# Two-layer decoder with convolution, differential attention and grouped mixture of experts

A Trainium2 kernel in raw Bass, and a series of changes to it. Each change is traced through the code, then its result is given.

The kernel runs a convolution layer and a differential attention layer, each followed by a routed set of 32 experts, over 512 tokens and 16 meta rows. Every engine has its own instruction stream, and explicit semaphores order the streams. Weights stream from the sync queue into a ring of six slots; `unit_used` frees a slot and `ring_landed` announces a load. Attention goes through 32 steps of a query tile and a head: the Pool pads the queries, the tensor engine writes two score halves into PSUM banks 0 to 3, the vector engine takes masked maxima, the scalar engine applies Exp, and the weights are then mixed, transposed through banks 4 and 5 and multiplied with `V` into banks 6 and 7. After each group of eight heads, `copy_o`, `norm_heads`, `root_heads`, `turn_o` and `take_o` normalise the group and transpose it into `actT`.

## The inputs

The reference program's inputs, by name, type and shape:

~~~text
x: float32 [1, 512, 1024]
meta_tokens: float32 [16, 1024]
a_norm: float32 [1, 1024]
a_w_in: float32 [1, 1024, 3072]
a_conv: float32 [1, 3, 1024]
a_w_out: float32 [1, 1024, 1024]
kv_norm: float32 [1024]
w_kv: float32 [1024, 2048]
b_norm: float32 [1, 1024]
b_w_q: float32 [1, 1024, 1024]
b_lambda: float32 [1, 4, 64]
b_subln: float32 [1, 128]
b_w_out: float32 [1, 1024, 1024]
ffn_norm: float32 [2, 1024]
r_group: float32 [2, 1024, 4]
r_group_b: float32 [2, 4]
r_expert: float32 [2, 1024, 32]
r_expert_b: float32 [2, 32]
e_gate: float32 [2, 32, 1024, 512]
e_up: float32 [2, 32, 1024, 512]
e_down: float32 [2, 32, 512, 1024]
final_norm: float32 [1024]
~~~

## The kernel

This version passes the check below. Parts that the changes do not touch are left out, as marked.

~~~python
import math
from contextlib import ExitStack
import concourse.bass as bass
from concourse import mybir
F32 = mybir.dt.float32
U32 = mybir.dt.uint32
I32 = mybir.dt.int32
ALU = mybir.AluOpType
ACT = mybir.ActivationFunctionType
AX = mybir.AxisListType.X
P = 128
D = 1024
KC = D // P
SEQ, META = 512, 16
NX = SEQ // P
LEN = SEQ + META
HALF = LEN // 2
W = 512
FE = 512
FC = FE // P
G, EPG = 4, 8
E = G * EPG
HD, NH = 64, 8
ROT = HD // 4
EPS = 1e-6
LAM_INIT = 0.8 - 0.6 * math.exp(-0.3)
C = 64
NBLK = -(-LEN // C)
SPREAD = 1024
EMPTY = 4 * SPREAD
DH = D // 2
MAXMORE = 16
MORE_STEPS = 2 * MAXMORE + 4
RING = 6
UNIT = KC * W
U_IN, U_AOUT, U_MOE0 = 0, 6, 8
U_KV = U_MOE0 + 3 * E
U_Q = U_KV + 4
U_BOUT = U_Q + 2
U_MOE1 = U_BOUT + 2
U_MOE = (U_MOE0, U_MOE1)
ORDER = (("down", "gate", "up"), ("gate", "up", "down"))
PAIRS = E // 2
CONST = {}
# ... lines 45 to 49 left out
NCONST = _at
def rows(t):
    return P if t < NX else META
def cols(t):
    return (META + t * P, META + (t + 1) * P) if t < NX else (0, META)
class Tally:
    def __init__(self, eng, sem):
        self.eng, self.sem, self.n = eng, sem, 0
    def order(self, ins):
        ins.then_inc(self.sem, 1)
        self.n += 1
        self.eng.wait_ge(self.sem, self.n)
def build(nc, x, meta_tokens, a_norm, a_w_in, a_conv, a_w_out, kv_norm, w_kv, b_norm, b_w_q, b_lambda, b_subln,
          b_w_out, ffn_norm, r_group, r_group_b, r_expert, r_expert_b, e_gate, e_up, e_down, final_norm, table, out):
    with ExitStack() as ctx:
        def sb(name, shape, dt=F32):
            return ctx.enter_context(nc.sbuf_tensor(name, shape, dt))
        def sem(name):
            return ctx.enter_context(nc.semaphore(name))
        hn_dram = [nc.dram_tensor(f"hn_rows{l}", [(LEN, SEQ)[l], D], F32).ap() for l in range(2)]
        y_dram = [nc.dram_tensor(f"expert_rows{l}", [2 * SPREAD, D], F32).ap() for l in range(2)]
        hn_halves = [a.rearrange("r (a n) -> (r a) n", a=2) for a in hn_dram]
        y_halves = [a.rearrange("r (a n) -> (r a) n", a=2) for a in y_dram]
        ring = sb("ring", [P, RING, UNIT])
        h = sb("h", [P, NX + 1, D])
        act17 = sb("act17", [P, KC * LEN])
        arena = sb("arena", [P, 2 * KC * LEN + (NX + 1) * D])
        nat = sb("nat", [P, 2, D])
        knat = sb("knat", [P, 2, W])
        const = sb("const", [P, NCONST])
        gain = sb("gain", [P, 5, KC])
        block_gain = sb("block_gain", [P, 2, KC])
        conv = sb("conv", [P, 3 * KC])
        wr = sb("wr", [P, 2, KC, G + E])
        rbias = sb("rbias", [P, 2, G + E])
        subln = sb("subln", [P, P])
        lam = sb("lam", [P, 8])
        ssq = sb("ssq", [P, 8])
        rstd = sb("rstd", [P, 8])
        gate = sb("gate", [P, 2, NX + 1])
        src_row = sb("src_row", [P, E], U32)
        dst_row = sb("dst_row", [P, E], U32)
        src_now = sb("src_now", [P, 2], U32)
        dst_now = sb("dst_now", [P, 2], U32)
        counted = sb("counted", [1, E])
        n_more = sb("n_more", [1, 2])
        n_more_i = sb("n_more_i", [1, 1], I32)
        more_i = sb("more_i", [1, 2, MAXMORE], I32)
        small = sb("small", [P, 64])
        rope = sb("rope", [P, 16 * ROT])
        actT = act17[:, :].rearrange("p (k n) -> p k n", k=KC)
        y_out = act17[:, 0:2 * DH].rearrange("p (b n) -> p b n", b=2)
        xT = act17[:, 1024:2048].rearrange("p (b n) -> p b n", b=2)
# ... lines 103 to 119 left out
        V = arena[:, KC * LEN:KC * LEN + 5 * D].rearrange("p (t n) -> p t n", n=D)
# ... lines 121 to 144 left out
        def cst(name, r=P):
            a, n = CONST[name]
            return const[0:r, a:a + n]
        ident = cst("ident")
        ps = ctx.enter_context(nc.psum_tensor("ps", [P, 8, W], F32))
# ... lines 150 to 203 left out
        N_PARAM = 17
        def tiles_of(layer):
            return NX + 1 if layer == 0 else NX
        JOBS = ([("k", f, t) for f in range(2) for t in range(NX + 1)]
                + [("v", f, t) for f in range(2) for t in range(NX + 1)]
                + [("q", f, t) for f in range(2) for t in range(NX)])
        ROT_JOBS = [p for p, j in enumerate(JOBS) if j[0] != "v"]
        STEPS = [(i, hh) for i in range(NX) for hh in range(NH)]
        def keys(i):
            return META + P * (i + 1)
        def score_view(n):
            i = STEPS[n][0]
            if i < NX - 1:
                return ps[:, 2 * (n % 2):2 * (n % 2) + 2, 0:keys(i)]
            return flat[:, 0:4 * W].rearrange("p (c n) -> p c n", c=2)[:, :, 0:keys(i)]
        def landed(eng, n):
            eng.wait_ge(ring_landed[n % RING], 16 * (n // RING + 1))
        def expert_unit(layer, q, u, part):
            n = U_MOE[layer] + 3 * u + ORDER[layer].index(part)
            return n % RING, 16 * (n // RING + 1) + 16 * q
        def bcast(ap, n, at):
            return ap.unsqueeze(at).to_broadcast([*ap.shape[:at], n, *ap.shape[at:]])
        def load_more(eng, layer):
            eng.wait_ge(more_known, layer + 1)
            return eng.value_load(n_more_i[0:1, 0:1], min_val=0, max_val=MAXMORE)
        @block.sync
        def _(sp):
            free_at = {}
            def unit(n, src, **k):
                if n >= RING:
                    sp.wait_ge(unit_used, free_at[n % RING])
                free_at[n % RING] = n + 1
                sp.dma_start(ring[:, n % RING, :].rearrange("p (k n) -> p k n", **k), src).then_inc(ring_landed[n % RING], 16)
# ... lines 237 to 243 left out
            for f in range(2):
                for s, part in enumerate((1, 2, 0)):
                    unit(U_IN + 3 * f + s, w_in[:, :, part * D + f * W:part * D + (f + 1) * W], k=KC)
            w_o = a_w_out[0].rearrange("(k p) n -> p k n", p=P)
            for f in range(2):
                unit(U_AOUT + f, w_o[:, :, f * W:(f + 1) * W], k=KC)
            def expert_load(layer, part, ex, dst, landing):
                w = {"gate": e_gate, "up": e_up, "down": e_down}[part][layer, ex].rearrange("o a b -> (o a) b")
                if part == "down":
                    sp.dma_start(dst.rearrange("p (k n) -> p k n", k=FC), w.rearrange("(f p) n -> p f n", p=P)).then_inc(landing, 16)
                else:
                    sp.dma_start(dst.rearrange("p (a m) -> p a m", a=2),
                                 w.rearrange("(a p c) n -> p a (c n)", a=2, c=KC // 2)).then_inc(landing, 16)
            def experts(layer):
                done = {"gate": 2, "up": 2, "down": 3}
                def pair(q, first):
                    for u in range(2):
                        for part in ORDER[layer] if first else ("gate", "up", "down"):
                            n = U_MOE[layer] + 3 * u + ORDER[layer].index(part)
                            if first:
                                sp.wait_ge(unit_used, free_at[n % RING])
                            else:
                                sp.wait_ge(unit_used, q * 6 + (U_MOE[layer] - 6 + 3 * u + done[part]))
                            expert_load(layer, part, bass.ds(q * 2 + u, 1), ring[:, n % RING, :], ring_landed[n % RING])
                            free_at[n % RING] = U_MOE[layer] + 3 * (E - 2 + u) + done[part]
                pair(0, True)
                with sp.Fori(1, PAIRS) as q:
                    pair(q, False)
                more = load_more(sp, layer)
                with sp.If(more > 0):
                    sp.wait_ge(more_steps[layer], MORE_STEPS)
                    with sp.Fori(0, more) as b:
                        ex = sp.value_load(more_i[0:1, 1, bass.ds(b, 1)], min_val=0, max_val=E - 1)
                        sp.wait_ge(more_down[layer], b + 1)
                        for j, part in enumerate(ORDER[1]):
                            expert_load(layer, part, bass.ds(ex, 1), more_w[:, j, :], more_w_landed[layer])
                sp.nop()
            experts(0)
# ... lines 282 to 290 left out
            experts(1)
            sp.wait_ge(o_ready, NX)
            sp.dma_start(final_gain, final_norm.partition_broadcast(P)).then_inc(final_landed, 16)
            for t in range(NX):
                sp.wait_ge(final_ready, t + 1)
# ... lines 296 to 299 left out
        def _(pool):
            def alone():
                pool.sem_inc(passed, 1)
            pool.wait_ge(param_landed, 16 * N_PARAM)
            for l in range(2):
                a = l * KC * (G + E)
                nc.gpsimd.tensor_copy(wr[:, l, :, 0:G], stage[:, a:a + KC * G].rearrange("p (k n) -> p k n", k=KC)).then_inc(params_ready, 1)
                nc.gpsimd.tensor_copy(wr[:, l, :, G:], stage[:, a + KC * G:a + KC * (G + E)].rearrange("p (k n) -> p k n", k=KC)).then_inc(params_ready, 1)
            def root_heads(i):
                pool.wait_ge(heads_meaned, i + 1)
                nc.gpsimd.tensor_tensor(small[:, 32:40], small[:, 24:32], cst("minus_half"), ALU.pow).then_inc(heads_rooted, 1)
                pool.wait_ge(heads_rooted, i + 1)
            def moe(layer):
                nt = tiles_of(layer)
                for t in range(nt):
                    pool.wait_ge(scaled, 5 * (1 + 2 * layer) + t + 1)
                    pool.dma_start(hn_dram[layer][t * P:t * P + rows(t), :], nat[0:rows(t), t % 2, :]).then_inc(hn_stored[layer][t % 2], 16)
                for b in range(2):
                    pool.wait_ge(hn_stored[layer][b], 16 * ((nt + 1 - b) // 2))
                pool.wait_ge(rows_ready, 2 * (layer + 1))
                def gather(b, column, n):
                    nc.gpsimd.tensor_copy(src_now[:, b:b + 1], src_row[:, bass.ds(column, 1)]).then_inc(index_set[layer], 1)
                    pool.wait_ge(index_set[layer], n + 1)
                    alone()
                    pool.indirect_dma_start(nat[:, b, 0:DH], None, hn_halves[layer], bass.IndirectOffsetOnAxis(src_now[:, b:b + 1], 0),
                                            bounds_check=2 * (LEN, SEQ)[layer] - 1, oob_is_err=False).then_inc(gathered[layer][b], 16)
                def pair(q, first, last):
                    for u in range(2):
                        n = q * 4 + 2 + 2 * u if not last else q * 4 + 2 + u
                        pool.wait_ge(y_ready, E * layer + q * 2 + u + 1)
                        if not first:
                            pool.wait_ge(scattered[layer][u], q * 16)
                        nc.gpsimd.tensor_copy(dst_now[:, u:u + 1], dst_row[:, bass.ds(q * 2 + u, 1)]).then_inc(index_set[layer], 1)
                        pool.wait_ge(index_set[layer], n + 1)
                        alone()
                        pool.indirect_dma_start(y_halves[layer], bass.IndirectOffsetOnAxis(dst_now[:, u:u + 1], 0), y_out[:, u, :], None,
                                                bounds_check=4 * SPREAD - 1, oob_is_err=False).then_inc(scattered[layer][u], 16)
                        if not last:
                            pool.wait_ge(x_turned, E * layer + q * 2 + u + 1)
                            gather(u, q * 2 + u + 2, n + 1)
                gather(0, 0, 0)
                gather(1, 1, 1)
                pair(0, True, False)
                with pool.Fori(1, PAIRS - 1) as q:
                    pair(q, False, False)
                pair(PAIRS - 1, False, True)
                for b in range(2):
                    pool.wait_ge(scattered[layer][b], 16 * PAIRS)
                more = load_more(pool, layer)
                with pool.If(more > 0):
                    pool.wait_ge(more_steps[layer], MORE_STEPS)
                    pool.wait_ge(more_rows[layer], 2)
                    with pool.Fori(0, more) as b:
                        column = pool.value_load(more_i[0:1, 0, bass.ds(b, 1)], min_val=0, max_val=(NBLK - 1) * E - 1)
                        nc.gpsimd.tensor_copy(src_now[:, 0:1], src_more[:, bass.ds(column, 1)]).then_inc(more_index[layer], 1)
                        nc.gpsimd.tensor_copy(dst_now[:, 0:1], dst_more[:, bass.ds(column, 1)]).then_inc(more_index[layer], 1)
                        pool.wait_ge(more_index[layer], b * 2 + 2)
                        alone()
                        pool.indirect_dma_start(nat[:, 0, 0:DH], None, hn_halves[layer], bass.IndirectOffsetOnAxis(src_now[:, 0:1], 0),
                                                bounds_check=2 * (LEN, SEQ)[layer] - 1, oob_is_err=False).then_inc(more_gathered[layer], 16)
                        pool.wait_ge(more_y[layer], b + 1)
                        alone()
                        pool.indirect_dma_start(y_halves[layer], bass.IndirectOffsetOnAxis(dst_now[:, 0:1], 0), y_out[:, 0, :], None,
                                                bounds_check=4 * SPREAD - 1, oob_is_err=False).then_inc(more_scattered[layer], 16)
                        pool.wait_ge(more_scattered[layer], b * 16 + 16)
                pool.nop()
                for t in range(nt):
                    if t >= 4:
                        pool.wait_ge(combined[layer], t - 3)
                    for k in range(2):
                        pool.dma_start(y_in[0:rows(t), t % 4, k, :], y_dram[layer][k * SPREAD + t * P:k * SPREAD + t * P + rows(t), :]
                                       ).then_inc(y_landed[layer][t % 4], 16)
            moe(0)
            nc.gpsimd.memset(V[:, NX, :], 0.0).then_inc(v_cleared, 1)
            pool.wait_ge(proj_done, len(JOBS))
            nc.gpsimd.memset(third[:, 4 * LEN:], 0.0).then_inc(pads_clear, 1)
            pool.wait_ge(pads_clear, 1)
            pool.wait_ge(rot_copied, len(ROT_JOBS))
            for n, (i, hh) in enumerate(STEPS):
                if n >= 2:
                    pool.wait_ge(scores_done, 2 * (n - 1))
                for c in range(2):
                    nc.gpsimd.tensor_copy(q_pad[c * HD:(c + 1) * HD, n % 2, c, :], actT[c * HD:(c + 1) * HD, hh, i * P:(i + 1) * P]
                                          ).then_inc(q_padded, 1)
                if n >= NH + 3 and n % NH == 3:
                    pool.wait_ge(q_padded, 2 * n + 2)
                    root_heads(n // NH - 1)
            pool.wait_ge(q_padded, 2 * len(STEPS))
            root_heads(NX - 1)
            moe(1)
        @block.scalar
        def _(act):
            step = Tally(act, act_step)
            for i, g in enumerate((ffn_norm[0], kv_norm, ffn_norm[1], b_norm[0])):
                act.dma_start(gain[:, 1 + i, :], g.rearrange("(p k) -> p k", k=KC)).then_inc(param_landed, 16)
            for l in range(2):
                act.dma_start(block_gain[:, l, :].rearrange("p (a c) -> p a c", a=2),
                              ffn_norm[l].rearrange("(a p c) -> p a c", a=2, c=KC // 2)).then_inc(param_landed, 16)
            for l in range(2):
                a = l * KC * (G + E)
                act.dma_start(stage[:, a:a + KC * G], r_group[l].rearrange("(p k) n -> p (k n)", k=KC)).then_inc(param_landed, 16)
                act.dma_start(stage[:, a + KC * G:a + KC * (G + E)], r_expert[l].rearrange("(p k) n -> p (k n)", k=KC)).then_inc(param_landed, 16)
                act.dma_start(rbias[:, l, 0:G], r_group_b[l].partition_broadcast(P)).then_inc(param_landed, 16)
                act.dma_start(rbias[:, l, G:], r_expert_b[l].partition_broadcast(P)).then_inc(param_landed, 16)
            act.dma_start(stage_conv, a_conv[0].rearrange("w (j p) -> (w j) p", p=P)).then_inc(param_landed, 16)
            act.dma_start(subln[:, :], b_subln[0].partition_broadcast(P)).then_inc(param_landed, 16)
            act.dma_start(stage_lam, b_lambda[0].rearrange("a b -> (a b)").partition_broadcast(P)).then_inc(param_landed, 16)
            def root_mean_square(phase, t):
                r = rows(t)
                step.order(nc.scalar.activation(nat[0:r, t % 2, :], h[0:r, t, :], ACT.Square, scale=1.0 / math.sqrt(D),
                                                accum_out=ssq[0:r, t:t + 1]))
                nc.scalar.activation(ssq[0:r, t:t + 1], ssq[0:r, t:t + 1], ACT.Sqrt, bias=cst("eps", r)).then_inc(squared, 1)
            def norm_tile(phase, t):
                r = rows(t)
                if t >= 2:
# ... lines 415 to 430 left out
            def moe(layer):
                for t in range(tiles_of(layer)):
                    act.wait_ge(mixed, (NX + 1) * layer + t + 1)
                    norm_tile(1 + 2 * layer, t)
                for k in range(2):
                    act.wait_ge(shifted, 2 * layer + k + 1)
                    e_view = (cand[:, 0:tiles_of(layer), 0:G], rv[:, 3, 0:tiles_of(layer)])[k]
                    nc.scalar.activation(e_view, e_view, ACT.Exp).then_inc(exped, 1)
                def pair(q, first):
                    for u in range(2):
                        base = U_MOE[layer] + 3 * u
                        act.wait_ge(unit_used, q * 6 + base + 2)
                        nc.scalar.activation(silu[:, u, :], ps[:, 2 + u, 0:FE // 2], ACT.Silu).then_inc(silu_ready, 1)
                        act.wait_ge(hidden_turned, E * layer + q * 2 + u + 1)
                        nc.scalar.copy(hT[:, u, :], ps[:, 4 + u, 0:FE // 2]).then_inc(hT_ready, 1)
                        act.wait_ge(unit_used, q * 6 + base + 3)
                        if not first:
                            act.wait_ge(scattered[layer][u], q * 16)
                        nc.scalar.copy(y_out[:, u, :], ps[:, 6 + u, :]).then_inc(y_ready, 1)
                pair(0, True)
                with act.Fori(1, PAIRS) as q:
                    pair(q, False)
                more = load_more(act, layer)
                with act.If(more > 0):
                    act.wait_ge(scattered[layer][0], 16 * PAIRS)
                    with act.Fori(0, more) as b:
                        act.wait_ge(more_up[layer], b + 1)
                        nc.scalar.activation(silu[:, 0, :], ps[:, 2, 0:FE // 2], ACT.Silu).then_inc(more_silu[layer], 1)
                        act.wait_ge(more_h_turned[layer], b + 1)
                        nc.scalar.copy(hT[:, 0, :], ps[:, 4, 0:FE // 2]).then_inc(more_hT[layer], 1)
                        act.wait_ge(more_down[layer], b + 2)
                        nc.scalar.copy(y_out[:, 0, :], ps[:, 6, :]).then_inc(more_y[layer], 1)
                act.nop()
# ... lines 464 to 470 left out
            for p, (kind, f, t) in enumerate(JOBS):
# ... lines 472 to 482 left out
                nc.scalar.copy(dst, ps[0:r, 4 + p % 4, :]).then_inc(proj_copied, 1)
            def copy_aT(n):
                i = STEPS[n][0]
                act.wait_ge(a_turned, n + 1)
                if n >= 2:
                    act.wait_ge(av_done, n - 1)
                else:
                    act.wait_ge(pads_clear, 1)
                nc.scalar.copy(probT[:, n % 2, 0:(i + 1) * P], flat[:, 4 * W:4 * W + (i + 1) * P]).then_inc(aT_copied, 1)
                nc.scalar.copy(probT[0:META, n % 2, 4 * P:5 * P], flat[0:META, 5 * W:5 * W + P]).then_inc(aT_copied, 1)
            def copy_o(i):
                act.wait_ge(av_done, NH * (i + 1))
                if i >= 2:
                    act.wait_ge(o_turned, i - 1)
                nc.scalar.copy(nat[:, i % 2, :], flat[:, 6 * W:8 * W]).then_inc(o_copied, 1)
                act.wait_ge(o_copied, i + 1)
                if i == 0:
                    act.wait_ge(rot_turned, len(ROT_JOBS))
                if i >= 1:
                    act.wait_ge(o_ready, i)
                nc.scalar.activation(square, nat[:, i % 2, :], ACT.Square).then_inc(o_squared, 1)
            for n, (i, hh) in enumerate(STEPS):
                if n >= NH + 2 and n % NH == 2:
                    copy_o(n // NH - 1)
                if n >= 2:
                    act.wait_ge(a_turned, n - 1)
                s = score_view(n)
                for c in range(2):
                    act.wait_ge(max_ready, 2 * n + c + 1)
                    nc.scalar.activation(prob[:, n % 2, c, 0:keys(i)], s[:, c, :], ACT.Exp, bias=small[:, 4 + 2 * (n % 2) + c:5 + 2 * (n % 2) + c],
                                         scale=HD ** -0.5, accum_out=small[:, 8 + 2 * (n % 2) + c:9 + 2 * (n % 2) + c]).then_inc(exp_done, 1)
                if n >= 1:
                    copy_aT(n - 1)
            copy_aT(len(STEPS) - 1)
            copy_o(NX - 1)
            moe(1)
            for t in range(NX):
                act.wait_ge(combined[1], t + 1)
                if t >= 2:
                    act.wait_ge(stored[t % 2], 16 * (t // 2))
                root_mean_square(4, t)
        @block.tensor
        def _(pe):
            mm = nc.tensor.matmul
            def turn(phase, t, free):
# ... lines 528 to 531 left out
                for k in range(KC):
                    last = nc.tensor.transpose(flat[:, k * P:k * P + r], nat[0:r, t % 2, k:D:KC], ident[0:r, 0:r])
                last.then_inc(turned[phase], 1)
            pe.wait_ge(const_landed, 32)
            for t in range(NX + 1):
                turn(0, t, lambda t: t)
            pe.wait_ge(param_landed, 16 * N_PARAM)
            nc.tensor.transpose(ps[:, 2, 0:3 * KC], stage_conv, ident[0:3 * KC, 0:3 * KC]).then_inc(conv_turned, 1)
            pe.wait_ge(turned_out[0], NX + 1)
# ... lines 541 to 591 left out
            def turn_block(b):
                pe.sem_inc(passed, 1)
                for c in range(KC // 2):
                    last = nc.tensor.transpose(ps[:, b, c * P:(c + 1) * P], nat[:, b, c:DH:KC // 2], ident)
                return last
            def turn_hidden(b):
                pe.sem_inc(passed, 1)
                for c in range(2):
                    last = nc.tensor.transpose(ps[:, 4 + b, c * P:(c + 1) * P], hidden[:, b, c * P:(c + 1) * P], ident)
                return last
            def down(b, w):
                for f in range(FC):
                    a, c = divmod(f, 2)
# ... lines 605 to 614 left out
            def moe(layer, src, col):
# ... lines 616 to 637 left out
                table_rows(0, nt).then_inc(tabled, 1)
                def pair(q, first, last_pair):
                    for u in range(2):
                        (gs, gv), (us, uv), (ds, dv) = (expert_unit(layer, q, u, part) for part in ("gate", "up", "down"))
                        pe.wait_ge(ring_landed[gs], gv)
                        pe.wait_ge(ring_landed[us], uv)
                        pe.wait_ge(xT_ready, E * layer + q * 2 + u + 1)
                        gate_up(u, ring[:, gs:us + 1, :]).then_inc(unit_used, 2)
                        if not (last_pair and u == 1):
                            pe.wait_ge(gathered[layer][1 - u], q * 16 + 16 * (1 + u))
                            turn_block(1 - u).then_inc(x_turned, 1)
                        pe.wait_ge(hidden_ready, E * layer + q * 2 + u + 1)
                        turn_hidden(u).then_inc(hidden_turned, 1)
                        pe.wait_ge(ring_landed[ds], dv)
                        if not first:
                            pe.wait_ge(y_ready, E * layer + q * 2 + u - 1)
                        pe.wait_ge(hT_ready, E * layer + q * 2 + u + 1)
                        down(u, ring[:, ds, :]).then_inc(unit_used, 1)
                pe.wait_ge(gathered[layer][0], 16)
                turn_block(0).then_inc(x_turned, 1)
# ... lines 658 to 662 left out
                with pe.If(more > 0):
# ... lines 664 to 668 left out
                    with pe.Fori(0, more) as b:
# ... lines 670 to 676 left out
                        pe.wait_ge(more_hT[layer], b + 1)
                        down(0, more_w[:, 2, :]).then_inc(more_down[layer], 1)
                pe.nop()
            moe(0, actT2, lambda t: cols(t)[0])
# ... lines 681 to 698 left out
            def turn_rot(n):
# ... lines 700 to 706 left out
                last.then_inc(rot_turned, 1)
            turn(2, 0, None)
            turn(2, 1, lambda t: 2 * t)
            nrot = 0
            for p in range(len(JOBS)):
                project(p)
                if p + 2 <= NX:
                    turn(2, p + 2, lambda t: 2 * t)
                while p >= NX - 1 and nrot < len(ROT_JOBS) and ROT_JOBS[nrot] <= p - 1:
                    turn_rot(nrot)
                    nrot += 1
            while nrot < len(ROT_JOBS):
                turn_rot(nrot)
                nrot += 1
            def scores(n):
                i, hh = STEPS[n]
                s = score_view(n)
                pe.wait_ge(q_padded, 2 * n + 2)
                for c in range(2):
                    if i == NX - 1:
                        pe.wait_ge(exp_done, 2 * n - 1 + c)
                    elif n >= 2 and c == 0:
                        pe.wait_ge(exp_done, 2 * (n - 1))
                    q = q_pad[:, n % 2, c, :]
                    for a in range(0, keys(i), W):
                        b = min(a + W, keys(i))
                        last = mm(s[:, c, a:b], q, kT[:, hh, a:b], start=True, stop=True)
                    last.then_inc(scores_done, 1)
            def turn_a(n):
                i = STEPS[n][0]
                pe.wait_ge(a_ready, n + 1)
                if n >= 1:
                    pe.wait_ge(aT_copied, 2 * n)
                for j in range(i + 1):
                    nc.tensor.transpose(flat[:, 4 * W + j * P:4 * W + (j + 1) * P], prob[:, n % 2, 0, META + j * P:META + (j + 1) * P], ident)
                nc.tensor.transpose(ps[:, 5, 0:P], prob[:, n % 2, 0, 0:P], ident).then_inc(a_turned, 1)
            def weigh(n):
                i, hh = STEPS[n]
                pe.wait_ge(aT_copied, 2 * n + 2)
                if hh == 0 and i >= 1:
                    pe.wait_ge(o_copied, i)
                o = flat[:, 6 * W + hh * P:6 * W + (hh + 1) * P]
                mm(o, probT[:, n % 2, 4 * P:5 * P], V[:, NX, hh * P:(hh + 1) * P], start=True, stop=False)
                for j in range(i + 1):
                    last = mm(o, probT[:, n % 2, j * P:(j + 1) * P], V[:, j, hh * P:(hh + 1) * P], start=False, stop=(j == i))
                last.then_inc(av_done, 1)
            def turn_o(i):
                pe.wait_ge(o_ready, i + 1)
                for k in range(KC):
                    last = nc.tensor.transpose(flat[:, 4 * W + k * P:4 * W + (k + 1) * P], nat[:, i % 2, k * P:(k + 1) * P], ident)
                last.then_inc(o_turned, 1)
            pe.wait_ge(rot_copied, len(ROT_JOBS))
            pe.wait_ge(proj_copied, len(JOBS))
            last_n = len(STEPS) - 1
            for n in range(len(STEPS) + 2):
                if n <= last_n:
                    scores(n)
                if n >= 2:
                    weigh(n - 2)
                if n >= NH + 5 and n % NH == 5:
                    turn_o(n // NH - 1)
                    pe.wait_ge(oT_copied, n // NH)
                if 1 <= n <= last_n + 1:
                    turn_a(n - 1)
            turn_o(NX - 1)
            pe.wait_ge(oT_copied, NX)
            pe.wait_ge(o_copied, NX)
            moe(1, actT, lambda t: t * P)
        @block.vector
        def _(dve):
            v = nc.vector
            step = Tally(dve, dve_step)
            order = step.order
            def rstd_tile(phase, t):
                r = rows(t)
                dve.wait_ge(squared, 5 * phase + t + 1)
                v.reciprocal(rstd[0:r, t:t + 1], ssq[0:r, t:t + 1]).then_inc(rstd_ready, 1)
            def gained(dst, t, g):
                r = rows(t)
                return v.tensor_tensor(dst, flat[:, 0:KC * P].rearrange("p (k n) -> p k n", k=KC)[:, :, 0:r],
                                       bcast(gain[:, g, :], r, 2), ALU.mult)
            dve.wait_ge(const_landed, 32)
            for t in range(NX + 1):
                rstd_tile(0, t)
                dve.wait_ge(turned[0], t + 1)
                gained(actT[:, :, cols(t)[0]:cols(t)[1]], t, 0).then_inc(turned_out[0], 1)
            dve.wait_ge(conv_turned, 1)
            v.tensor_copy(conv[:, :], ps[:, 2, 0:3 * KC]).then_inc(conv_ready, 1)
            dve.wait_ge(param_landed, 16 * N_PARAM)
            lp = stage_lam.rearrange("p (a b d) -> p a b d", a=2, b=2)
            order(v.tensor_tensor(lp[:, :, 0, :], lp[:, :, 0, :], lp[:, :, 1, :], ALU.mult))
            v.tensor_reduce(lam[:, 0:2], lp[:, :, 0, :], AX, ALU.add).then_inc(lam_ready, 1)
            order(v.tensor_scalar(subln[:, :], subln[:, :], 1.0 - LAM_INIT, None, ALU.mult))
            order(v.memset(cu[:, 0:2], 0.0))
            dve.wait_ge(conv_ready, 1)
            halves = lambda ap: ap.rearrange("p (a n) -> p a n", a=2)
            for j in range(KC):
# ... lines 804 to 815 left out
                dve.wait_ge(b_taken, j + 1)
            def first_max(vals, n, width, top, index, onehot):
                tmp = work[:, 0:n, 0:width]
                iota = bcast(cst("iota")[:, 0:width], n, 1)
# ... lines 820 to 824 left out
            def moe(layer):
                nt = tiles_of(layer)
                ph = 1 + 2 * layer
                def add_tile(t):
                    r, b = rows(t), 4 + 2 * (t % 2)
                    dve.wait_ge(out_done, (NX + 1) * layer + t + 1)
                    v.tensor_tensor(h[0:r, t, :], h[0:r, t, :], flat[0:r, b * W:(b + 2) * W], ALU.add).then_inc(mixed, 1)
                def norm_rest(t):
                    rstd_tile(ph, t)
                    dve.wait_ge(turned[ph], t + 1)
                    gained(actT[:, :, cols(t)[0]:cols(t)[1]], t, ph).then_inc(turned_out[ph], 1)
                for t in range(nt):
                    add_tile(t)
# ... lines 838 to 845 left out
                L = logit[:, 0:nt, :]
# ... lines 847 to 850 left out
                ex = cand[:, 0:nt, 0:G]
                v.tensor_tensor(ex, L[:, :, 0:G], bcast(gtop, G, 2), ALU.subtract).then_inc(shifted, 1)
                prod = work[:, 0:nt, :]
                order(v.tensor_tensor(prod.rearrange("p t (g e) -> p t g e", g=G), L[:, :, G:].rearrange("p t (g e) -> p t g e", g=G),
                                      bcast(ghot, EPG, 3), ALU.mult))
                sel = leg[:, 0:nt, :]
                order(v.tensor_reduce(sel, prod.rearrange("p t (g e) -> p t e g", g=G), AX, ALU.add))
                oh = hot[:, 0, 0:nt, :]
                first_max(sel, nt, EPG, v0, i0, oh)
                order(v.scalar_tensor_tensor(sel, oh, -3.0e38, sel, ALU.mult, ALU.add))
                first_max(sel, nt, EPG, v1, i1, oh)
                v.tensor_tensor(e1, v1, v0, ALU.subtract).then_inc(shifted, 1)
                eid = rv[:, 10:12, 0:nt]
                for k, ik in enumerate((i0, i1)):
                    order(v.scalar_tensor_tensor(eid[:, k, :], gidx, float(EPG), ik, ALU.mult, ALU.add))
                ch = chosen[:, 0:2 * nt, :]
                for k in range(2):
                    order(v.tensor_tensor(ch[:, k * nt:(k + 1) * nt, :], bcast(cst("iota"), nt, 1), bcast(eid[:, k, :], E, 2), ALU.is_equal))
                order(v.tensor_tensor(member[:, 0:nt, :], ch[:, 0:nt, :], ch[:, nt:2 * nt, :], ALU.add))
                if nt > NX:
                    order(v.tensor_scalar(member[:, NX, :], member[:, NX, :], cst("head"), None, ALU.mult))
                order(v.memset(member[:, nt, :], 0.0))
                order(v.memset(before[:, 0, :], 0.0))
                for t in range(nt):
                    order(v.tensor_tensor(before[:, t + 1, :], before[:, t, :], member[:, t, :], ALU.add))
                dve.sem_inc(members, 1)
                for k in range(2):
                    order(v.tensor_tensor(row_of[:, k * nt:(k + 1) * nt, :], ch[:, k * nt:(k + 1) * nt, :],
                                          bcast(cst("row")[:, 5 * k:5 * k + nt], E, 2), ALU.mult))
                    if nt > NX:
                        order(v.tensor_scalar(row_of[:, k * nt + NX, :], row_of[:, k * nt + NX, :], cst("head"), None, ALU.mult))
                dve.wait_ge(exped, 2 * layer + 1)
                order(v.tensor_reduce(psum_g, ex, AX, ALU.add))
                order(v.reciprocal(pg, psum_g))
                dve.wait_ge(exped, 2 * layer + 2)
                den = rv[:, 9, 0:nt]
                order(v.tensor_scalar(den, e1, 1.0, None, ALU.add))
                order(v.reciprocal(den, den))
                order(v.tensor_tensor(gate[:, 0, 0:nt], pg, den, ALU.mult))
                order(v.tensor_tensor(gate[:, 1, 0:nt], gate[:, 0, 0:nt], e1, ALU.mult))
                dve.wait_ge(ranked, layer + 1)
                rank = ps[:, 3, 0:nt * E].rearrange("p (t e) -> p t e", t=nt)
# ... lines 893 to 895 left out
                order(v.tensor_reduce(ranks, work[:, 0:2 * nt, :], AX, ALU.add))
                v.tensor_tensor(at_slot[:, 0:2 * nt, :], bcast(cst("slot"), 2 * nt, 1), bcast(ranks, C, 2), ALU.is_equal).then_inc(placed, 1)
                order(v.tensor_copy(counted[:, :], ps[0:1, 3, nt * E:(nt + 1) * E]))
                flags = spread.rearrange("p (b e) -> p b e", e=E)
# ... lines 900 to 917 left out
                def pair(q, last):
                    for u in range(2):
                        dve.wait_ge(silu_ready, E * layer + q * 2 + u + 1)
                        v.tensor_tensor(hidden[:, u, :], silu[:, u, :], ps[:, 2 + u, FE // 2:], ALU.mult).then_inc(hidden_ready, 1)
                        if not (last and u == 1):
                            dve.wait_ge(x_turned, E * layer + q * 2 + u + 2)
                            take_x(1 - u).then_inc(xT_ready, 1)
# ... lines 925 to 972 left out
            for t in range(NX + 1):
                combine(0, t)
                rstd_tile(2, t)
                dve.wait_ge(turned[2], t + 1)
                gained(actT[:, :, cols(t)[0]:cols(t)[1]], t, 2).then_inc(turned_out[2], 1)
                if t < NX:
                    gained(actT2[:, :, t * P:(t + 1) * P], t, 4).then_inc(turned_out[2], 1)
            def rotate(n):
# ... lines 981 to 986 left out
                X = knat[0:r, n % 2, :].rearrange("p (g d) -> p g d", d=HD)[:, :, 0:ROT]
                A = rope[0:r, 0:8 * ROT].rearrange("p (g d) -> p g d", g=8)
                B = rope[0:r, 8 * ROT:16 * ROT].rearrange("p (g d) -> p g d", g=8)
# ... lines 990 to 996 left out
            def take_rot(n):
                kind, f, t = JOBS[ROT_JOBS[n]]
                r = rows(t)
                dve.wait_ge(rot_turned, n + 1)
                dst, a = (kT, cols(t)[0]) if kind == "k" else (actT, t * P)
                src = ps[:, 2 + n % 2, :].rearrange("p (c n) -> p c n", c=4)[:, :, 0:r]
                v.tensor_copy(dst[:, 4 * f:4 * f + 4, a:a + r], src).then_inc(rot_copied, 1)
            for n in range(len(ROT_JOBS)):
                rotate(n)
                if n >= 1:
                    take_rot(n - 1)
            take_rot(len(ROT_JOBS) - 1)
            dve.wait_ge(lam_exp, 1)
            order(v.tensor_tensor(lam[:, 4:5], lam[:, 3:4], lam[:, 2:3], ALU.subtract))
            order(v.tensor_scalar(lam[:, 5:6], lam[:, 4:5], -LAM_INIT, None, ALU.add))
            def maxima(n):
                i = STEPS[n][0]
                s = score_view(n)
                for c0, c1 in ((0, 2),) if i < NX - 1 else ((0, 1), (1, 2)):
                    dve.wait_ge(scores_done, 2 * n + c1)
                    order(v.memset(s[0:HD, c0:c1, keys(i) - HD:keys(i)], -3.4028235e38))
                    if n:
                        dve.wait_ge(max_ready, 2 * n + c0)
                    order(v.tensor_reduce(small[:, c0:c1], s[:, c0:c1, :], AX, ALU.max))
                    o = 4 + 2 * (n % 2)
                    v.tensor_scalar(small[:, o + c0:o + c1], small[:, c0:c1], -HD ** -0.5, None, ALU.mult).then_inc(max_ready, c1 - c0)
            def difference(n):
                k = keys(STEPS[n][0])
                o = 8 + 2 * (n % 2)
                dve.wait_ge(exp_done, 2 * n + 2)
                if n:
                    dve.wait_ge(a_ready, n)
                order(v.reciprocal(small[:, 12:14], small[:, o:o + 2]))
                order(v.tensor_tensor(small[:, 14:15], small[:, 13:14], lam[:, 5:6], ALU.mult))
                order(v.tensor_scalar(prob[:, n % 2, 1, 0:k], prob[:, n % 2, 1, 0:k], small[:, 14:15], None, ALU.mult))
                v.scalar_tensor_tensor(prob[:, n % 2, 0, 0:k], prob[:, n % 2, 0, 0:k], small[:, 12:13], prob[:, n % 2, 1, 0:k],
                                       ALU.mult, ALU.add).then_inc(a_ready, 1)
            def norm_heads(i):
                dve.wait_ge(o_squared, i + 1)
                order(v.tensor_reduce(small[:, 16:24], square.rearrange("p (h d) -> p h d", d=P), AX, ALU.add))
                v.tensor_scalar(small[:, 24:32], small[:, 16:24], 1.0 / P, EPS, ALU.mult, ALU.add).then_inc(heads_meaned, 1)
                dve.wait_ge(heads_rooted, i + 1)
                o = nat[:, i % 2, :].rearrange("p (h d) -> p h d", d=P)
                order(v.tensor_tensor(o, o, bcast(small[:, 32:40], P, 2), ALU.mult))
                v.tensor_tensor(o, o, bcast(subln[:, :], NH, 1), ALU.mult).then_inc(o_ready, 1)
            def take_o(i):
                dve.wait_ge(o_turned, i + 1)
                v.tensor_copy(actT[:, :, i * P:(i + 1) * P], flat[:, 4 * W:6 * W].rearrange("p (k n) -> p k n", k=KC)).then_inc(oT_copied, 1)
            for n in range(len(STEPS)):
                if n >= 1:
                    difference(n - 1)
                maxima(n)
                if n >= NH + 3 and n % NH == 3:
                    norm_heads(n // NH - 1)
                if n >= NH + 5 and n % NH == 5:
                    take_o(n // NH - 1)
            difference(len(STEPS) - 1)
            norm_heads(NX - 1)
            take_o(NX - 1)
            moe(1)
            dve.wait_ge(final_landed, 16)
            for t in range(NX):
                combine(1, t)
                dve.wait_ge(squared, 5 * 3 + NX + t + 1)
                order(v.reciprocal(rstd[:, t:t + 1], ssq[:, t:t + 1]))
                v.scalar_tensor_tensor(nat[:, t % 2, :], h[:, t, :], rstd[:, t:t + 1], final_gain, ALU.mult, ALU.mult).then_inc(final_ready, 1)
_INS = ["x", "meta_tokens", "a_norm", "a_w_in", "a_conv", "a_w_out", "kv_norm", "w_kv", "b_norm", "b_w_q", "b_lambda", "b_subln",
# ... lines 1064 to 1067 left out
    def put(name, values):
        a, n = CONST[name]
        t[:, a:a + n] = values
# ... lines 1071 to 1094 left out
def kernel(**inputs):
# ... lines 1096 to 1100 left out
    for name in _INS:
        a = _np.ascontiguousarray(inputs[name])
        arrays[f"in_{name}"] = a
        args.append(nc.dram_tensor(f"in_{name}", a.shape, mybir.dt.from_np(a.dtype), kind="ExternalInput").ap())
    table = constants()
    arrays["in_table"] = table
    args.append(nc.dram_tensor("in_table", table.shape, F32, kind="ExternalInput").ap())
    args.append(nc.dram_tensor("out", (1, SEQ, D), F32, kind="ExternalOutput").ap())
# ... lines 1109 to 1112 left out
~~~

## The check

Each version is built for the chip and then run in the instruction-level simulator with its race detector on. The run must end, and the outputs must be finite and agree with the reference within bounds. A version can fail by a data race (a PSUM bank conflict among them), a semaphore race, a deadlock, NaN or inf, wrong values, a read of memory that it has not written, or a refusal by the build. The simulator fills memory that was never written with NaN and refuses most reads of bytes that still belong to an earlier tile.

## Change 1, to the kernel above

~~~diff
--- before.py
+++ after.py
@@ -508,7 +508,6 @@
                     act.wait_ge(a_turned, n - 1)
                 s = score_view(n)
                 for c in range(2):
-                    act.wait_ge(max_ready, 2 * n + c + 1)
                     nc.scalar.activation(prob[:, n % 2, c, 0:keys(i)], s[:, c, :], ACT.Exp, bias=small[:, 4 + 2 * (n % 2) + c:5 + 2 * (n % 2) + c],
                                          scale=HD ** -0.5, accum_out=small[:, 8 + 2 * (n % 2) + c:9 + 2 * (n % 2) + c]).then_inc(exp_done, 1)
                 if n >= 1:
~~~

The change removes the scalar engine's wait on max_ready before each Exp of the attention loop, leaving the a_turned wait as the only one directly ahead of it. Two things are to be checked: whether each Exp reads its bias columns of small only after maxima has written them, and whether it reads score_view only after scores and the masking memset have finished there.

At step 0 the tests `n >= NH + 2` and `n >= 2` are both false, so the scalar queue goes from its last projection copy, the 28th increment of `proj_copied`, straight to the first Exp. The bias of that Exp is column 4 of `small`, which `maxima(0)` fills with its `v.tensor_scalar`. The tensor engine starts `scores(0)` only behind `pe.wait_ge(proj_copied, len(JOBS))`. Then `maxima(0)` waits for `scores_done` 2 and runs a memset, a reduction and that scaling. The Exp issues ahead of this whole chain and reads a bias column that has not been filled.

The score operand has the same gap. `score_view(0)` is columns 0 to 143 of banks 0 and 1, and neither the matmuls of `scores(0)` nor the masking memset is ordered ahead of the Exp. Those banks already hold the transposes that `turn` wrote through `flat`, so this operand is stale but written. Both faults sit in the same first instruction, and the read of `small` is the one that touches memory never written.

Verdict: it reads memory that it has not written, or goes out of bounds.

Result: the version read memory that it had not written, or went out of bounds.

~~~text
RuntimeError: Attempt to read data for sbuf tensor small (id: 31) accessed memory that's uninitialized
~~~

## Change 2, to the kernel above

~~~diff
--- before.py
+++ after.py
@@ -258,8 +258,8 @@
                 done = {"gate": 2, "up": 2, "down": 3}
                 def pair(q, first):
                     for u in range(2):
-                        for part in ORDER[layer] if first else ("gate", "up", "down"):
-                            n = U_MOE[layer] + 3 * u + ORDER[layer].index(part)
+                        for j, part in enumerate(ORDER[layer]):
+                            n = U_MOE[layer] + 3 * u + j
                             if first:
                                 sp.wait_ge(unit_used, free_at[n % RING])
                             else:
@@ -377,14 +377,12 @@
             pool.wait_ge(rot_copied, len(ROT_JOBS))
             for n, (i, hh) in enumerate(STEPS):
                 if n >= 2:
-                    pool.wait_ge(scores_done, 2 * (n - 1))
+                    pool.wait_ge(scores_done, n - 1)
                 for c in range(2):
                     nc.gpsimd.tensor_copy(q_pad[c * HD:(c + 1) * HD, n % 2, c, :], actT[c * HD:(c + 1) * HD, hh, i * P:(i + 1) * P]
                                           ).then_inc(q_padded, 1)
                 if n >= NH + 3 and n % NH == 3:
-                    pool.wait_ge(q_padded, 2 * n + 2)
                     root_heads(n // NH - 1)
-            pool.wait_ge(q_padded, 2 * len(STEPS))
             root_heads(NX - 1)
             moe(1)
         @block.scalar
@@ -504,11 +502,11 @@
             for n, (i, hh) in enumerate(STEPS):
                 if n >= NH + 2 and n % NH == 2:
                     copy_o(n // NH - 1)
+                act.wait_ge(max_ready, n + 1)
                 if n >= 2:
                     act.wait_ge(a_turned, n - 1)
                 s = score_view(n)
                 for c in range(2):
-                    act.wait_ge(max_ready, 2 * n + c + 1)
                     nc.scalar.activation(prob[:, n % 2, c, 0:keys(i)], s[:, c, :], ACT.Exp, bias=small[:, 4 + 2 * (n % 2) + c:5 + 2 * (n % 2) + c],
                                          scale=HD ** -0.5, accum_out=small[:, 8 + 2 * (n % 2) + c:9 + 2 * (n % 2) + c]).then_inc(exp_done, 1)
                 if n >= 1:
@@ -720,18 +718,19 @@
                 nrot += 1
             def scores(n):
                 i, hh = STEPS[n]
+                if i < NX - 1:
+                    if n >= 2:
+                        pe.wait_ge(exp_done, 2 * (n - 1))
+                else:
+                    pe.wait_ge(exp_done, 2 * n)
                 s = score_view(n)
                 pe.wait_ge(q_padded, 2 * n + 2)
                 for c in range(2):
-                    if i == NX - 1:
-                        pe.wait_ge(exp_done, 2 * n - 1 + c)
-                    elif n >= 2 and c == 0:
-                        pe.wait_ge(exp_done, 2 * (n - 1))
                     q = q_pad[:, n % 2, c, :]
                     for a in range(0, keys(i), W):
                         b = min(a + W, keys(i))
                         last = mm(s[:, c, a:b], q, kT[:, hh, a:b], start=True, stop=True)
-                    last.then_inc(scores_done, 1)
+                last.then_inc(scores_done, 1)
             def turn_a(n):
                 i = STEPS[n][0]
                 pe.wait_ge(a_ready, n + 1)
@@ -1012,14 +1011,13 @@
             def maxima(n):
                 i = STEPS[n][0]
                 s = score_view(n)
-                for c0, c1 in ((0, 2),) if i < NX - 1 else ((0, 1), (1, 2)):
-                    dve.wait_ge(scores_done, 2 * n + c1)
-                    order(v.memset(s[0:HD, c0:c1, keys(i) - HD:keys(i)], -3.4028235e38))
-                    if n:
-                        dve.wait_ge(max_ready, 2 * n + c0)
-                    order(v.tensor_reduce(small[:, c0:c1], s[:, c0:c1, :], AX, ALU.max))
-                    o = 4 + 2 * (n % 2)
-                    v.tensor_scalar(small[:, o + c0:o + c1], small[:, c0:c1], -HD ** -0.5, None, ALU.mult).then_inc(max_ready, c1 - c0)
+                dve.wait_ge(scores_done, n + 1)
+                order(v.memset(s[0:HD, :, keys(i) - HD:keys(i)], -3.4028235e38))
+                if n:
+                    dve.wait_ge(max_ready, n)
+                order(v.tensor_reduce(small[:, 0:2], s, AX, ALU.max))
+                o = 4 + 2 * (n % 2)
+                v.tensor_scalar(small[:, o:o + 2], small[:, 0:2], -HD ** -0.5, None, ALU.mult).then_inc(max_ready, 1)
             def difference(n):
                 k = keys(STEPS[n][0])
                 o = 8 + 2 * (n % 2)
@@ -1043,9 +1041,9 @@
                 dve.wait_ge(o_turned, i + 1)
                 v.tensor_copy(actT[:, :, i * P:(i + 1) * P], flat[:, 4 * W:6 * W].rearrange("p (k n) -> p k n", k=KC)).then_inc(oT_copied, 1)
             for n in range(len(STEPS)):
+                maxima(n)
                 if n >= 1:
                     difference(n - 1)
-                maxima(n)
                 if n >= NH + 3 and n % NH == 3:
                     norm_heads(n // NH - 1)
                 if n >= NH + 5 and n % NH == 5:
~~~

The change makes scores_done and max_ready count once per step, puts maxima(n) ahead of difference(n - 1), loads later expert pairs in ORDER[layer], and drops the q_padded waits around root_heads. Two things are to be checked: whether every scores_done, max_ready and exp_done threshold still covers both halves of score_view, and whether the reordered waits leave no cycle among the engines.

`last.then_inc(scores_done, 1)` now sits on the last matmul of the second half. The Trainium skill's TensorE page says matmuls complete in program order, so count n + 1 covers both halves, and the Pool's wait for n - 1 covers `scores(n - 2)`, the last reader of its `q_pad` slot. `maxima(n)` waits for n + 1, orders its memset and reduction over both halves, and raises `max_ready` to n + 1, which both Exps await. From step 2 to step 23 `scores(n)` asks `exp_done` for 2(n - 1), the last readers of its bank pair; from step 24, with all four banks in use, it asks for 2n.

`maxima(n)` needs `scores(n)`, hence no Exp later than n - 1. That Exp needs `maxima(n - 1)` and `turn_a(n - 3)`, both issued earlier. `turn_a(n - 1)` needs `difference(n - 1)`, which needs Exp n - 1 and stands behind `maxima(n)`, whose scores precede that transpose.

`heads_meaned` rises behind `maxima(n)`, hence behind `q_padded` 2n + 2, so `root_heads` finds the copies complete. Loading "down" first in layer 0 only awaits work on the preceding pair, already loaded.

Verdict: it passes the check.

Result: the version passed the check.

## Change 3, on top of change 2

~~~diff
--- before.py
+++ after.py
@@ -258,8 +258,8 @@
                 done = {"gate": 2, "up": 2, "down": 3}
                 def pair(q, first):
                     for u in range(2):
-                        for j, part in enumerate(ORDER[layer]):
-                            n = U_MOE[layer] + 3 * u + j
+                        for part in ORDER[layer] if first else ("gate", "up", "down"):
+                            n = U_MOE[layer] + 3 * u + ORDER[layer].index(part)
                             if first:
                                 sp.wait_ge(unit_used, free_at[n % RING])
                             else:
@@ -382,7 +382,9 @@
                     nc.gpsimd.tensor_copy(q_pad[c * HD:(c + 1) * HD, n % 2, c, :], actT[c * HD:(c + 1) * HD, hh, i * P:(i + 1) * P]
                                           ).then_inc(q_padded, 1)
                 if n >= NH + 3 and n % NH == 3:
+                    pool.wait_ge(q_padded, 2 * n + 2)
                     root_heads(n // NH - 1)
+            pool.wait_ge(q_padded, 2 * len(STEPS))
             root_heads(NX - 1)
             moe(1)
         @block.scalar
~~~

The change returns later expert pairs to the gate, up, down load order and puts back the two waits on q_padded ahead of root_heads. Two things are to be checked: whether each unit_used threshold in the load loop lets a ring slot be overwritten only after its last reader, and whether both q_padded thresholds are reached by copies already issued.

`ORDER[layer].index(part)` gives each part the same slot as in the version it starts from. In layer 0, where `U_MOE0` is 8, down, gate and up take slots 2, 3, 4 for u = 0 and 5, 0, 1 for u = 1. The tensor engine adds 2 to `unit_used` on `gate_up` and 1 on `down`. Counting from 8, expert 2(q - 1) + u brings it to 6q + 3u + 4 once gate and up are read, and to 6q + 3u + 5 once down is. The load loop's `q * 6 + (U_MOE[layer] - 6 + 3 * u + done[part])` gives exactly those numbers, and in layer 1 the base is 112 on both sides. Pair q waits only for work on pair q - 1, whose six units `pair(0, True)` or a preceding trip loaded.

Each Pool step issues two copies, and each adds 1 to `q_padded`. Steps 0 to n give 2n + 2, the threshold in the loop, and 32 steps give 64, which is `2 * len(STEPS)`. The copies of step n wait for `scores(n - 2)`, whose queries were padded by earlier steps, so both counts arrive.

Verdict: it passes the check.

Result: the version passed the check.
